# A change to a kernel

A Trainium2 kernel in raw Bass. Each change is traced through the code before it is run; then its result is given, and at the end why.

## The inputs

From the reference program:

~~~python
D_MODEL = 1024
BATCH = 1
SEQ = 256
DEPTH = 1
MIX_WIDTH = D_MODEL
SGU_GROUPS = 4
SGU_CH = D_MODEL // 8
SGU_WIDTH = SGU_GROUPS * SGU_CH
CHUNK = 128
DIFF_HEADS = 4
DIFF_QK_DIM = D_MODEL // 16
DIFF_V_DIM = 2 * DIFF_QK_DIM
DIFF_QK_WIDTH = DIFF_HEADS * 2 * DIFF_QK_DIM
DIFF_WIDTH = DIFF_HEADS * DIFF_V_DIM
Q_BLOCK = 128
IN_WIDTH = 2 * SGU_WIDTH + 2 * DIFF_QK_WIDTH + DIFF_WIDTH
MEM_LEN = 256
MEM_HEADS = 4
MEM_HEAD_DIM = D_MODEL // MEM_HEADS
MEM_WIDTH = MEM_HEADS * MEM_HEAD_DIM
N_GROUPS = 4
EXPERTS_PER_GROUP = 8
N_EXPERTS = N_GROUPS * EXPERTS_PER_GROUP
TOP_K = 2
D_EXPERT = D_MODEL // 2
EXPERT_BLOCK = 128
RMS_EPS = 1e-6
LN_EPS = 1e-5
N_MIXERS = 2
ATT_HEADS = 8
ATT_HEAD_DIM = D_MODEL // ATT_HEADS
MOBA_BLOCK = 256
MOBA_TOPK = 3
MOBA_QUERY_CHUNK = 32
MLSTM_HEADS = 8
MLSTM_DV = D_MODEL // MLSTM_HEADS
MLSTM_DQK = MLSTM_DV // 2
MLSTM_CHUNK = 64
GATE_SOFTCAP = 15.0
D_FF = 4 * D_MODEL
N_ATTN_LAYERS = (DEPTH + N_MIXERS - 1) // N_MIXERS
def setup_inputs(seed=0):
    out = dict(first_inputs(seed))
    for name, value in second_inputs(seed + 1).items():
        if name != "x":
            out[name + "_2"] = value
    return out
def setup_inputs(seed=0):
    import zlib
    import numpy as np
    out = dict(_drawn_inputs(seed))
    spreads = {}
    factors = {'sgu_ln_b': 3.914,
     'lambda_k1': 4.558,
     'lambda_q2': 4.616,
     'norm_xq': 2.844,
     'norm_mem': 3.618,
     'b_router_group': 50.016,
     'b_router_expert': 30.916,
     'norm_ffn': 3.055}
    for name, (base, spread) in spreads.items():
        noise = np.random.default_rng([zlib.crc32(name.encode()), seed]).standard_normal(out[name].shape)
        drawn = base * np.exp(spread * noise) if base else spread * noise
        out[name] = __import__('jax').numpy.asarray(drawn.astype(out[name].dtype))
    for name, factor in factors.items():
        out[name] = (out[name] * factor).astype(out[name].dtype)
    return out
~~~

## The kernel

This version passes the check below. Parts that the changes do not touch are left out, as marked.

~~~python
import math
import concourse.bass as bass
# ... lines 3 to 8 stand in the diff
P = 128
PIECE = 4096
RING = 9
SLOTS = 64
NEG = -1.0e30
RMS_EPS = 1e-6
LN_EPS = 1e-5
class Steps:
    def __init__(self, nc, name):
        self.sem = nc.alloc_semaphore(name)
# ... lines 19 to 23 left out
class Handoffs:
    AHEAD = 3
    def __init__(self, nc, prefix):
        names = ("built", "gathered", "rows", "turned", "xT", "routeT", "gate_up", "silu", "hidden",
                 "hidden_turned", "hiddenT", "down", "y", "scattered")
        self.sems = {name: nc.alloc_semaphore(prefix + name) for name in names}
        for name in names:
            nc.gpsimd.sem_inc(self.sems[name], self.AHEAD)
    def wait(self, engine, name, experts):
        engine.wait_ge(self.sems[name], experts + self.AHEAD)
    def passed(self, name, instruction):
        instruction.then_inc(self.sems[name], 1)
def build_program(nc, a, out):
    _, S, D = a["x"].shape
    NH = S // P
    KC = D // P
    M = a["mem"].shape[1]
    GROUPS, CHUNK = a["sgu_b"].shape[1:]
    SGU = GROUPS * P
# ... lines 43 to 47 left out
    NE = a["w_router_expert"].shape[2]
# ... lines 49 to 51 left out
    DFF = a["w_up_2"].shape[2]
# ... lines 53 to 57 left out
    PE, DVE, SC, POOL, SP = nc.tensor, nc.vector, nc.scalar, nc.gpsimd, nc.sync
    pe, dve, act, pool = Steps(nc, "pe_steps"), Steps(nc, "dve_steps"), Steps(nc, "act_steps"), Steps(nc, "pool_steps")
    waited = {}
    def wait(engine, *steps):
        for s in steps:
            if s is None:
                continue
            sem, value = s
            key = (id(engine), id(sem))
# ... lines 67 to 74 stand in the diff
    alibi = nc.alloc_sbuf_tensor("alibi", [P, S], F32)
    iota = nc.alloc_sbuf_tensor("iota", [P, P], F32)
    gains = nc.alloc_sbuf_tensor("gains", [P, 6, KC], F32)
    small = nc.alloc_sbuf_tensor("small", [P, 128], F32)
    pos = nc.alloc_sbuf_tensor("pos", [P, NH, NE + 1], F32)
    wts = nc.alloc_sbuf_tensor("wts", [P, NH, NE + 1], F32)
    spill_flag = nc.alloc_sbuf_tensor("spill_flag", [1, 1], I32)
    banks = [nc.alloc_psum_tensor(f"bank{i}", [P, 512], F32) for i in range(8)]
    bank_free = [None] * 8
    def tok(t):
        return t[:, :].rearrange("p (h n) -> p h n", h=NH)
    def chunks(t):
        return t[:, :].rearrange("p (c t) -> p c t", t=S)
    X, XN, XT = tok(arena[0]), tok(arena[1]), chunks(arena[2])
    slot_sem = [nc.alloc_semaphore(f"slot{i}") for i in range(RING)]
    released = []
    def slot(p):
        s = p % RING
        return ring[:, s * PIECE:(s + 1) * PIECE]
    def landed(p):
        return (slot_sem[p % RING], 16 * (p // RING + 1))
# ... lines 96 to 102 left out
    first = [cols(w_in, 2 * SGU), cols(w_in, 2 * SGU + 512), cols(w_in, 2 * SGU + 1024), cols(w_in, SGU), cols(w_in, 0),
             natural(w_out, 0), natural(w_out, 512),
             cols(w_kv, 0), cols(w_kv, 512), cols(w_q, 0), cols(w_q, 512), cols(w_kv, 1024), cols(w_kv, 1536),
             natural(w_om, 0), natural(w_om, 512)]
    P_OUT, P_KM, P_QM, P_VM, P_OM = 5, 7, 9, 11, 13
    NFIRST = len(first)
    w_qkv, w_o2, w_up2, w_down2 = a["attn_w_qkv_2"][0], a["attn_w_o_2"][0], a["w_up_2"][0], a["w_down_2"][0]
# ... lines 110 to 117 stand in the diff
    def W8(p):
        return slot(p).rearrange("p (c n) -> p c n", c=KC)
    loads = {}
    def load(name, dst, src, engine=SC):
        if name not in loads:
            loads[name] = [nc.alloc_semaphore("load_" + name), 0]
# ... lines 124 to 133 stand in the diff
    sgu_raw = arena[6][:, 0:512].rearrange("p (g s) -> p g s", g=GROUPS)
    sgu_wT = arena[5][:, 1024:1536].rearrange("p (g t) -> p g t", g=GROUPS)
    sgu_bias = arena[6][0:1, 512:1024]
    lam_rows = arena[6][:, 1024:1024 + 4 * DQK].rearrange("p (i n) -> p i n", i=4)
    subln = small[:, 0:1]
    load("sgu", sgu_raw, a["sgu_w"][0].rearrange("g t s -> t g s"), SP)
    for half, name in enumerate(("sgu_ln_g", "sgu_ln_b")):
        load("sgu", bc[:, 512 * half:512 * (half + 1)], a[name].rearrange("l g c -> l (g c)").partition_broadcast(P)
             .rearrange("q l n -> q (l n)"), SP)
    sgu_in = load("sgu", sgu_bias, a["sgu_b"].rearrange("l g c -> l (g c)"), SP)
# ... lines 144 to 152 left out
    wait(POOL, pool_const)
# ... lines 154 to 157 left out
    wait(POOL, al0)
# ... lines 159 to 163 left out
    rotating = [8]
    def next_bank():
        b = turn[0] % rotating[0]
        turn[0] += 1
        wait(PE, bank_free[b])
        return b
    def rsqrt(v, *ready):
        wait(POOL, *ready)
        return pool(POOL.tensor_tensor(v, v, minus_half[:, 0:v.shape[1]], ALU.pow))
    def inverse_rms(parts, squares, stat, *ready):
        in_psum = len(ready) and ready[0] == "psum"
        ready = ready[1:] if in_psum else ready
        wait(SC, *ready)
# ... lines 177 to 183 left out
        else:
            wait(DVE, *ready)
# ... lines 186 to 189 left out
        return rsqrt(stat[:, 0:1], v)
    def normalise(dst, src, col, ready):
        done = []
        for h in range(NH):
            stat = small[:, col + 2 * h:col + 2 * h + 2]
            parts = [src[:, h, 0:512], src[:, h, 512:1024]]
            sqr = dst[:, h, :] if dst is not src else XN[:, h, :]
            r = inverse_rms(parts, sqr, stat, *ready[h])
            wait(DVE, r)
            wait(SC, r)
# ... lines 200 to 206 stand in the diff
        for h in range(NH):
            wait(PE, *ready[h])
            steps = []
            for c4 in range(2):
                b = next_bank()
# ... lines 212 to 225 stand in the diff
                steps.append(e)
                bank_free[b] = e
            done.append(steps)
        return done
    def both(steps):
        return [t for half in steps for t in half]
    def token_major(lhs, p, h, *ready):
        wait(PE, landed(p), *ready)
        b = next_bank()
        w = W8(p)
        for k in range(KC):
            last = PE.matmul(banks[b][:, :], lhs[:, k, h * P:(h + 1) * P], w[:, k, :], start=k == 0, stop=k == KC - 1)
        return b, pe(last)
    def transposed(rhs, p, pair, *ready):
        wait(PE, landed(p), *ready)
        b = next_bank()
        w = W8(p)
        for n in range(2):
            o = (2 * pair + n) * P
            for k in range(KC):
                last = PE.matmul(banks[b][:, n * S:(n + 1) * S], w[:, k, o:o + P], rhs[:, k, :],
                                 start=k == 0, stop=k == KC - 1)
        return b, pe(last)
    def evacuate(dst, b, step, *free, scale=1.0, func=None, on_act=True):
        if on_act:
            wait(SC, step, *free)
            bank_free[b] = act(SC.activation(dst, banks[b][:, :], func or ACT.Copy, scale=scale))
        else:
            wait(DVE, step, *free)
            bank_free[b] = dve(DVE.tensor_scalar(dst, banks[b][:, :], scale, None, ALU.mult))
        return bank_free[b]
    def release(step):
        released.append(step)
        p = len(released) - 1 + RING
        if p < NFIRST:
            wait(SP, step)
            load_piece(p, first[p])
    def attention(units, scores, soften, turn, apply, fillers):
        fillers = list(fillers)
        for u in range(units + 3):
# ... lines 266 to 272 left out
            if 0 <= u - 3 < units:
# ... lines 274 to 276 left out
    NSETS = 4
    set_free = [None] * NSETS
    def scratch(u):
        i = u % NSETS
        return arena[1][:, 512 * i:512 * (i + 1)]
    def stats(u):
# ... lines 283 to 289 stand in the diff
    kT = arena[4][:, 1024:2048].rearrange("p (g t) -> p g t", t=S)
    for piece, dst, scale in ((Z_Q, qT, float(DQK) ** -0.5), (Z_K, kT, 1.0)):
        for pair in range(2):
            b, s = transposed(XT, piece, pair, *xT)
            qk_done = evacuate(dst[:, 2 * pair:2 * pair + 2, :].rearrange("p g t -> p (g t)"), b, s, scale=scale)
        release(s)
    lam = small[:, 40:44]
    lam_tmp = arena[6][:, 1024 + 4 * DQK:1024 + 6 * DQK].rearrange("p (i n) -> p i n", i=2)
# ... lines 298 to 309 left out
    done = {}
    def fill_values(h):
        b, s = token_major(XT, Z_VAL, h)
        done["values"] = evacuate(vv[:, h, :], b, s, on_act=False)
        if h == NH - 1:
            release(s)
    def fill_v(h):
        b, s = token_major(XT, Z_V, h)
        done["v", h] = evacuate(v[:, h, :], b, s, func=ACT.Gelu)
        if h == NH - 1:
            release(s)
    def fill_u(pair):
        b, s = transposed(XT, Z_U, pair)
        done["u"] = evacuate(uT[:, 2 * pair:2 * pair + 2, :].rearrange("p g t -> p (g t)"), b, s, func=ACT.Gelu)
        if pair:
            release(s)
    def fill_sgu_weights():
        wait(PE, sgu_in)
# ... lines 328 to 331 left out
        wait(POOL, copied)
# ... lines 333 to 343 left out
    def diff_scores(u):
        qb, h = divmod(u, DH)
        nk = (qb + 1) * P
        wait(PE, qk_done)
# ... lines 348 to 353 left out
    def diff_soften(u):
# ... lines 355 to 358 left out
        wait(DVE, score_step[u], alibi_ready, set_free[u % NSETS], *xn_turned)
# ... lines 360 to 386 left out
        bank_free[b] = turn_step[u] = act(SC.activation(scratch(u)[:, 256:256 + (qb + 1) * P],
                                                        banks[b][:, 0:(qb + 1) * P], ACT.Copy))
    def diff_apply(u):
        qb, h = divmod(u, DH)
        aT = scratch(u)[:, 256:512].rearrange("p (k q) -> p k q", q=P)
        wait(PE, turn_step[u], done["values"])
        if h == 0:
            wait(PE, bank_free[7])
# ... lines 395 to 400 left out
        wait(SC, set_free[u % NSETS], o_turned[0])
# ... lines 402 to 408 left out
        bank_free[7] = w3
        wait(DVE, w3)
        w3 = dve(DVE.tensor_scalar(ost, ost, 1.0 / P, RMS_EPS, ALU.mult, ALU.add))
        wait(DVE, rsqrt(ost, w3))
# ... lines 413 to 415 left out
    def diff_mix(qb):
        wait(PE, done["o", qb])
        b = next_bank()
        for h in range(DH):
            last = PE.transpose(banks[b][:, h * P:(h + 1) * P], o_sb[:, h, :], ident[:, :])
        o_turned[0] = pe(last)
        wait(SC, o_turned[0], subln_ready, neg_lam_ready)
        done["diff", qb] = act(SC.activation(mixedT[:, 4:8, qb * P:(qb + 1) * P],
                                             banks[b][:, :].rearrange("p (h t) -> p h t", t=P), ACT.Copy,
# ... lines 425 to 464 stand in the diff
    for n in range(NH):
        b = next_bank()
        for g in range(GROUPS):
            o = banks[b][:, g * P:(g + 1) * P]
            PE.matmul(o, v[:, n, g * P:(g + 1) * P], sgu_wT[:, g, :], start=True, stop=False)
            last = PE.matmul(o, ones[0:1, :], sgu_bias[0:1, g * P:(g + 1) * P], start=False, stop=True)
        sp_banks.append((b, pe(last)))
    diff_mix(1)
    for n, (b, s) in enumerate(sp_banks):
        wait(DVE, sp_banks[-1][1], done["sgu_raw_read"])
        bank_free[b] = dve(DVE.tensor_tensor(mixedT[:, 0:4, n * P:(n + 1) * P],
                                             banks[b][:, :].rearrange("p (g t) -> p g t", g=GROUPS),
                                             uT[:, :, n * P:(n + 1) * P], ALU.mult))
        mixed_sgu.append(bank_free[b])
    rotating[0] = 8
# ... lines 480 to 485 stand in the diff
            steps = []
            for half in range(2):
                b, s = token_major(lhs, first_piece + half, h, *ready)
                wait(DVE, s)
                xs = X[:, h, 512 * half:512 * (half + 1)]
                bank_free[b] = dve(DVE.tensor_tensor(xs, banks[b][:, :], xs, ALU.add))
                steps.append(bank_free[b])
                if h == NH - 1:
                    release(s)
            wrote.append(steps)
# ... lines 496 to 502 left out
    scaled = normalise(XN, X, 16, [(*x1[h], *both(scaled_m)) for h in range(NH)])
    for j in range(2):
        for pair in range(2):
# ... lines 506 to 509 left out
    xT = both(transpose_gained(XT, XN, G_XQ, (), scaled))
    qmT = chunks(arena[6])
    for j in range(2):
        for pair in range(2):
# ... lines 514 to 534 left out
    def mem_soften(h):
# ... lines 536 to 543 left out
        wait(SC, t, set_free[h % NSETS], *xn_turned)
# ... lines 545 to 547 left out
        bank_free[b] = t
# ... lines 549 to 561 left out
    def mem_apply(h):
        pT = scratch(h).rearrange("p (k q) -> p k q", q=S)
        wait(PE, turn_step[h], done["vm", h // 2])
# ... lines 565 to 571 left out
        done["om"] = evacuate(omT[:, 2 * h:2 * h + 2, :].rearrange("p c t -> p (c t)"), b, set_free[h % NSETS],
                              qm_done, on_act=False)
    attention(MH, mem_scores, mem_soften, mem_turn, mem_apply,
              [lambda: fill_vm(0, 0), lambda: fill_vm(0, 1), lambda: fill_vm(1, 0), lambda: fill_vm(1, 1)])
    x2, om_read = project_out(omT, P_OM, done["om"])
# ... lines 577 to 579 left out
    wait(SC, *set_free)
# ... lines 581 to 583 left out
    router_in = load("router", rb[:, NG:NR], a["b_router_expert"].partition_broadcast(P).rearrange("q l n -> q (l n)"))
    wait(POOL, *set_free)
    tri = arena[3][:, 384:512]
    tri0 = pool(POOL.memset(tri, 1.0))
    wait(POOL, tri0)
    tri_ready = pool(POOL.affine_select(out=tri, in_=tri, compare_op=ALU.is_gt, fill=0.0, base=0, pattern=[[1, P]],
                                        channel_multiplier=-1))
    rank = arena[3][:, 512:544]
    rank_ready = pool(POOL.iota(rank, pattern=[[-1, NE]], base=NE, channel_multiplier=0,
                                allow_small_or_imprecise_dtypes=True))
# ... lines 594 to 600 stand in the diff
                             start=k == 0, stop=k == KC - 1)
    s = pe(last)
# ... lines 603 to 608 stand in the diff
    el = tile3(688, EPG)
    tmp = tile3(704, NE)
    m1, m2, e2, den = tile3(768, 1), tile3(770, 1), tile3(772, 1), tile3(774, 1)
    hot1, hot2, el2 = tile3(784, EPG), tile3(800, EPG), tile3(816, EPG)
    wsel, asel = tile3(832, EPG), tile3(848, EPG)
    assigned, weight = tile3(864, NE), tile3(928, NE)
    def V(ins, *ready):
# ... lines 616 to 623 left out
    bank_free[b] = (dve.sem, dve.count)
# ... lines 625 to 644 left out
    V(DVE.scalar_tensor_tensor(out=el2, in0=hot1, scalar=-3.0e38, in1=el, op0=ALU.mult, op1=ALU.add))
# ... lines 646 to 656 left out
    V(DVE.tensor_tensor(wsel, wsel, el2, ALU.add))
    V(DVE.tensor_tensor(asel, hot1, hot2, ALU.add))
    for h in range(NH):
        for dst, sel in ((assigned, asel), (weight, wsel)):
            V(DVE.tensor_tensor(dst[:, h, :].rearrange("p (g e) -> p g e", g=NG),
                                sel[:, h, :].unsqueeze(1).to_broadcast([P, NG, EPG]),
                                hot_g[:, h, :].unsqueeze(2).to_broadcast([P, NG, EPG]), ALU.mult))
    V(DVE.memset(pos[:, :, NE:NE + 1], -1.0))
# ... lines 665 to 671 stand in the diff
    PE.matmul(banks[b][:, 2 * NE:3 * NE], ones[:, :], assigned[:, 0, :], start=True, stop=False)
    s = pe(PE.matmul(banks[b][:, 2 * NE:3 * NE], ones[:, :], assigned[:, 1, :], start=False, stop=True))
    wait(DVE, s)
    place = pos[:, :, 0:NE]
    V(DVE.tensor_scalar(place, banks[b][:, 0:2 * NE].rearrange("p (h n) -> p h n", h=NH), 1.0, None, ALU.add))
    V(DVE.tensor_tensor(place, place, assigned, ALU.mult))
    V(DVE.tensor_scalar(place, place, -1.0, None, ALU.add))
# ... lines 679 to 685 stand in the diff
    E3 = arena[3]
    ROWS = arena[4][:, 0:512]
    XTE = arena[4][:, 512:1024]
    SILU = arena[4][:, 1024:1024 + DE // JT]
    HID = arena[4][:, 1280:1280 + DE // JT]
    HT = arena[4][:, 1536:2048]
    YS = arena[5][:, 0:NY]
    ONEHOT = arena[5][:, 512:512 + 3 * NH * SLOTS].rearrange("p (j h s) -> p j h s", j=3, h=NH)
    ROUTE = arena[5][:, 1024:1024 + 3 * NH * P].rearrange("p (j h s) -> p j h s", j=3, h=NH)
    ROUTET = arena[6][:, 0:3 * NH * P].rearrange("p (j h t) -> p j h t", j=3, h=NH)
    SP_IOTA = arena[6][:, 1024:1024 + P]
    hn = XN.rearrange("t h (p c) -> t h c p", c=KC)
    gain_ffn = gains[:, G_FFN, :]
    HCH = DE // JT // P
# ... lines 700 to 713 stand in the diff
        for h in range(NH):
            DVE.tensor_scalar(ONEHOT[:, j, h, :], places[:, 0:SLOTS], pos[:, h, bass.ds(e, 1)], None, ALU.is_equal)
        for h in range(NH):
            last = DVE.tensor_scalar(ROUTE[:, j, h, :], places[:, :], pos[:, h, bass.ds(e, 1)], wts[:, h, bass.ds(e, 1)],
                                     ALU.is_equal, ALU.mult)
        q.passed("built", last)
    def gather(q, n, j):
        q.wait(PE, "built", n + 1)
        q.wait(PE, "xT", n)
# ... lines 723 to 748 left out
    def routeT_out(q, n, j, scattered):
        q.wait(SC, "turned", n + 1)
        q.wait(SC, "scattered", scattered)
        q.passed("routeT", SC.activation(ROUTET[:, j, :, :].rearrange("p h t -> p (h t)"), MISC[:, 0:NH * P],
                                         ACT.Copy))
    def gate_up(q, n, w):
        q.wait(PE, "xT", n + 1)
# ... lines 756 to 764 left out
    def silu_out(q, n):
        q.wait(SC, "gate_up", n + 1)
# ... lines 767 to 779 left out
    def hiddenT_out(q, n):
        q.wait(SC, "hidden_turned", n + 1)
        q.wait(SC, "down", n)
        q.passed("hiddenT", SC.activation(HT[:, 0:HCH * P], MISC[:, 256:256 + HCH * P], ACT.Copy))
    def down(q, n, w):
# ... lines 785 to 795 left out
    def y_out(q, n):
        q.wait(DVE, "down", n + 1)
        q.wait(DVE, "scattered", n)
        q.passed("y", DVE.tensor_copy(YS, DN[:, 0:NY]))
    def scatter(q, n, j, halves, signal=True):
        q.wait(PE, "y", n + 1)
        q.wait(PE, "routeT", n + 1)
        for h in halves:
            for t in range(JT):
                o = (t * NY) % 512
                last = PE.matmul(ACC[2 * h + t * NY // 512][:, o:o + NY],
                                 ROUTET[t * SLOTS:(t + 1) * SLOTS, j, h, :], YS[t * SLOTS:(t + 1) * SLOTS, :],
                                 start=False, stop=True, tile_position=(t * SLOTS, 0), skip_group_check=True)
        if signal:
            q.passed("scattered", last)
# ... lines 811 to 820 stand in the diff
        p = NFIRST + 3 * n0 + part
        return slot_sem[p % RING], 16 * (p // RING + 1) + 16 * i
    q = Handoffs(nc, "moe_")
    def step(n, n0, i, route_next=True, scatter_prev=True, build_next=True):
        w = (NFIRST + 3 * n0) % RING
# ... lines 826 to 831 left out
        for part in (0, 1):
            PE.wait_ge(*weights_of(n0, i, part))
# ... lines 834 to 845 left out
            scatter(q, n - 1, (j + 2) % 3, (1,))
        PE.wait_ge(*weights_of(n0, i, 2))
        down(q, n, w)
# ... lines 849 to 863 stand in the diff
    rows_out(q, 0)
    turn_rows(q, 0, 0, 0)
    xT_out(q, 0)
    routeT_out(q, 0, 0, 0)
    step(0, 0, 0, scatter_prev=False)
    ROUNDS = (NE - 2) // 3
    assert NE == 2 + 3 * ROUNDS
    with nc.Fori(0, ROUNDS) as i:
        for j in range(3):
            expert_stream(i * 3 + (2 + j), 2 + j)
# ... lines 874 to 883 stand in the diff
    SPILL_W = 3
    passes = S // SLOTS - 1
    with nc.If(spill > 0):
        for engine in engines:
            q.wait(engine, "scattered", NE)
        for m in range(passes):
            if m:
                sq.wait(DVE, "built", m * NE)
            DVE.tensor_scalar(SP_IOTA, iota[:, :], float(SLOTS * (m + 1)), None, ALU.add).then_inc(spill_iota_sem, 1)
            DVE.wait_ge(spill_iota_sem, m + 1)
            with nc.Fori(0, NE) as e:
                n = e + m * NE
                sq.wait(SP, "down", n)
                expert_loads(e, SPILL_W, spill_sem)
# ... lines 898 to 905 left out
                gate_up(sq, n, SPILL_W)
                silu_out(sq, n)
                hidden_out(sq, n)
                turn_hidden(sq, n, n + 1)
                hiddenT_out(sq, n)
                PE.wait_ge(spill_sem[2], (n + 1) * 16)
                down(sq, n, SPILL_W)
                y_out(sq, n)
# ... lines 914 to 935 stand in the diff
        wait(DVE, r, gain_in)
        steps = []
        for j in range(2):
            b = bank_of(h, j)
            steps.append(dve(into(b, h, j, stat[:, 0:1])))
            bank_free[b] = steps[-1]
        return steps
    moe_out = (q.sems["scattered"], NE + q.AHEAD)
    def final_row(b, h, j, r):
        o = slice(512 * j, 512 * (j + 1))
        return DVE.scalar_tensor_tensor(out=X[:, h, o], in0=banks[b][:, :], scalar=r, in1=bc[:, o], op0=ALU.mult,
                                        op1=ALU.mult)
    x3 = [gained_rms(h, lambda h, j: 2 * h + j, final_row, final_in, moe_out) for h in range(NH)]
    for b in range(4, 8):
# ... lines 950 to 973 stand in the diff
        wait(PE, qk_done)
        b = score_banks[h] = next_bank()
        for qb in range(NH):
            nk = (qb + 1) * P
            last = PE.matmul(banks[b][:, qb * S:qb * S + nk], q2T[:, h, qb * P:(qb + 1) * P], k2T[:, h, 0:nk],
                             start=True, stop=True)
        score_step[h] = pe(last)
    def own_soften(h):
        b = score_banks[h]
        sc = scratch(h).rearrange("p (q k) -> p q k", q=NH)
        s_ps = banks[b][:, :].rearrange("p (q k) -> p q k", q=NH)
        st = stats(h)
        wait(DVE, score_step[h], set_free[h % NSETS], *xn_turned)
# ... lines 987 to 990 left out
        bank_free[b] = t
# ... lines 992 to 1008 left out
    def own_turn(h):
# ... lines 1010 to 1012 left out
        PE.transpose(banks[b][:, 0:P], sc[:, 0:P], ident[:, :])
        PE.transpose(banks[b][:, P:2 * P], sc[:, S:S + P], ident[:, :])
        t = pe(PE.transpose(banks[b][:, 2 * P:3 * P], sc[:, S + P:S + 2 * P], ident[:, :]))
        wait(SC, t)
        turn_step[h] = bank_free[b] = act(SC.activation(sc[:, 0:3 * P], banks[b][:, 0:3 * P], ACT.Copy))
    def own_apply(h):
        pT = scratch(h)
        wait(PE, turn_step[h], done["v2", h // 4])
        b = next_bank()
# ... lines 1022 to 1029 stand in the diff
        o = slice(512 * j, 512 * (j + 1))
        return DVE.scalar_tensor_tensor(out=XN[:, h, o], in0=banks[b][:, :], scalar=r, in1=bc[:, o], op0=ALU.mult,
                                        op1=ALU.mult)
    def post_norm(h, bank_of, gain_in, *ready):
        normed = gained_rms(h, bank_of, post_row, gain_in, *ready)
        steps = []
        for j in range(2):
            o = slice(512 * j, 512 * (j + 1))
# ... lines 1038 to 1084 stand in the diff
            o = slice(512 * j, 512 * (j + 1))
            wait(SP, x_ready[h][j])
            SP.dma_start(out[0, h * P:(h + 1) * P, o], X[:, h, o]).then_inc(stored, 16)
    SP.wait_ge(stored, 16 * NH * 2)
INPUTS = ("x", "mem", "norm_mix", "w_in", "sgu_ln_g", "sgu_ln_b", "sgu_w", "sgu_b", "lambda_q1", "lambda_k1",
          "lambda_q2", "lambda_k2", "diff_subln", "w_out", "norm_xq", "norm_mem", "w_q_mem", "w_kv_mem", "w_o_mem",
          "norm_ffn", "w_router_group", "b_router_group", "w_router_expert", "b_router_expert", "w_gate", "w_up",
          "w_down", "norm_final", "norm_mix_pre_2", "norm_mix_post_2", "norm_ffn_pre_2", "norm_ffn_post_2", "w_up_2",
# ... lines 1093 to 1105 left out
~~~

## The check

Each version is built for the chip and then run in the instruction-level simulator with its race detector on. The run must end, and the outputs must be finite and agree with the reference within bounds. A version can fail by a data race, a semaphore race, a deadlock, NaN or inf, wrong values, a read of memory that it has not written, or a refusal by the build. The simulator fills memory that was never written with NaN and refuses most reads of bytes that still belong to an earlier tile. The race detector takes semaphore waits and drains, with what follows from them, as order. Queue order serves between TensorE's matmuls and transposes, except in the row-tile case below; on another engine it does not order a compute instruction's write after an earlier compute instruction's read, whatever the distance. It also counts as data races, when nothing orders them, two engines on one PSUM bank and 32-partition quadrant, reads included; two matmuls from different row tiles of one tiling mode into one bank and quadrant; and two Pool instructions in which different Q7 cores both read or both write the same 16 partitions, the cores being counted from each operand's start partition. A wait on an engine's compute instruction covers its earlier compute instructions. Most reads of SBUF or PSUM bytes last written under another tensor's name are refused, padding included.

## Change 1, to the kernel above

~~~diff
--- before.py
+++ after.py
@@ -3,6 +3,7 @@
 from concourse import mybir
 F32 = mybir.dt.float32
 I32 = mybir.dt.int32
+F32R = mybir.dt.float32r
 ALU = mybir.AluOpType
 ACT = mybir.ActivationFunctionType
 AX = mybir.AxisListType.X
@@ -67,8 +68,12 @@
             if waited.get(key, 0) < value:
                 engine.wait_ge(sem, value)
                 waited[key] = value
+    at = -(-nc.sbuf_base // 32) * 32
     ring = nc.alloc_sbuf_tensor("ring", [P, RING * PIECE], F32)
     arena = [nc.alloc_sbuf_tensor(f"arena{i}", [P, 2048], F32) for i in range(7)]
+    arena_at = at + RING * PIECE * 4
+    def rounded(name, n, offset):
+        return nc.alloc_sbuf_tensor_at(name, [P, n], F32R, offset=offset)
     bc = nc.alloc_sbuf_tensor("gain_rows", [P, 1024], F32)
     ident = nc.alloc_sbuf_tensor("ident", [P, P], F32)
     ones = nc.alloc_sbuf_tensor("ones", [P, P], F32)
@@ -110,8 +115,7 @@
     second = ([cols(w_qkv, 512 * i) for i in range(6)] + [natural(w_o2, 0), natural(w_o2, 512)]
               + [cols(w_up2, 512 * i) for i in range(DFF // 512)]
               + [w_down2.rearrange("(c p) n -> p c n", p=P)[:, 4 * i:4 * i + 4, :] for i in range(DFF // 512)])
-    P_SECOND = NFIRST + 3 * NE
-    P_QKV, P_O2, P_UP, P_DOWN = P_SECOND, P_SECOND + 6, P_SECOND + 8, P_SECOND + 8 + DFF // 512
+    S_Q, S_K, S_V, S_O2, S_UP, S_DOWN = 0, 2, 4, 6, 8, 8 + DFF // 512
     def load_piece(p, src):
         n = src.shape[2]
         SP.dma_start(slot(p).rearrange("p (c n) -> p c n", n=n), src).then_inc(slot_sem[p % RING], 16)
@@ -124,10 +128,14 @@
         loads[name][1] += 16
         engine.dma_start(dst, src).then_inc(loads[name][0], 16)
         return (loads[name][0], loads[name][1])
+    G_MIX, G_XQ, G_MEM, G_FFN, G_PRE2, G_FFN2 = range(6)
+    def load_gain(load_name, i, name):
+        return load(load_name, gains[:, i, :], a[name][0].rearrange("(p c) -> p c", c=KC))
+    gain_mix_in = load_gain("gain_mix", G_MIX, "norm_mix")
     x_in = [load(f"x{h}", X[:, h, :], a["x"][0, h * P:(h + 1) * P, :], SP) for h in range(NH)]
-    G_MIX, G_XQ, G_MEM, G_FFN, G_PRE2, G_FFN2 = range(6)
-    for i, name in enumerate(("norm_mix", "norm_xq", "norm_mem", "norm_ffn", "norm_mix_pre_2", "norm_ffn_pre_2")):
-        gains_in = load("gains", gains[:, i, :], a[name][0].rearrange("(p c) -> p c", c=KC))
+    for i, name in ((G_XQ, "norm_xq"), (G_MEM, "norm_mem"), (G_FFN, "norm_ffn"), (G_PRE2, "norm_mix_pre_2"),
+                    (G_FFN2, "norm_ffn_pre_2")):
+        gains_in = load_gain("gains", i, name)
     for p in range(4):
         load_piece(p, first[p])
     vv = arena[5][:, 0:1024].rearrange("p (h n) -> p h n", h=NH)
@@ -200,7 +208,8 @@
             done.append([dve(DVE.tensor_scalar(dst[:, h, 0:512], parts[0], stat[:, 0:1], None, ALU.mult)),
                          act(SC.activation(dst[:, h, 512:1024], parts[1], ACT.Copy, scale=stat[:, 0:1]))])
         return done
-    def transpose_gained(dst, src, gain, free, ready):
+    def transpose_gained(dst, src, gain, free, ready, low=None, gain_in=None):
+        gain_in = gain_in or gains_in
         s = src.rearrange("t h (p c) -> t h c p", c=KC)
         wait(PE, ident_ready)
         done = []
@@ -212,14 +221,27 @@
                 for c in range(4):
                     last = PE.transpose(banks[b][:, c * P:(c + 1) * P], s[:, h, 4 * c4 + c, :], ident[:, :])
                 t = pe(last)
-                if c4:
-                    wait(SC, t, gains_in, *free)
+                if low is not None:
+                    wait(SC, t, gain_in, *free)
+                    for c in range(4):
+                        k = 4 * c4 + c
+                        e = act(SC.activation(dst[:, k, h * P:(h + 1) * P], banks[b][:, c * P:(c + 1) * P], ACT.Copy,
+                                              scale=gains[:, gain, k:k + 1]))
+                    wait(DVE, e)
+                    for c in range(4):
+                        k = 4 * c4 + c
+                        o = slice(h * P, (h + 1) * P)
+                        e = dve(DVE.scalar_tensor_tensor(out=low[:, k, o], in0=banks[b][:, c * P:(c + 1) * P],
+                                                         scalar=gains[:, gain, k:k + 1], in1=dst[:, k, o].bitcast(F32),
+                                                         op0=ALU.mult, op1=ALU.subtract))
+                elif c4:
+                    wait(SC, t, gain_in, *free)
                     for c in range(4):
                         k = 4 * c4 + c
                         e = act(SC.activation(dst[:, k, h * P:(h + 1) * P], banks[b][:, c * P:(c + 1) * P], ACT.Copy,
                                               scale=gains[:, gain, k:k + 1]))
                 else:
-                    wait(DVE, t, gains_in, *free)
+                    wait(DVE, t, gain_in, *free)
                     e = dve(DVE.tensor_tensor(dst[:, 0:4, h * P:(h + 1) * P],
                                               banks[b][:, :].rearrange("p (c t) -> p c t", c=4),
                                               gains[:, gain, 0:4].unsqueeze(2).to_broadcast([P, 4, P]), ALU.mult))
@@ -283,7 +305,7 @@
         i = u % NSETS
         return small[:, 48 + 8 * i:56 + 8 * i]
     scaled = normalise(XN, X, 16, [(t,) for t in x_in])
-    xT = both(transpose_gained(XT, XN, G_MIX, (), scaled))
+    xT = both(transpose_gained(XT, XN, G_MIX, (), scaled, gain_in=gain_mix_in))
     uT = arena[3][:, 0:1024].rearrange("p (g t) -> p g t", t=S)
     v = arena[3][:, 1024:2048].rearrange("p (h n) -> p h n", h=NH)
     qT = arena[4][:, 0:1024].rearrange("p (g t) -> p g t", t=S)
@@ -425,40 +447,36 @@
                                              scale=small[:, 1:2]))
         bank_free[b] = done["diff", qb]
     vg = v.rearrange("p h (g c) -> p (h g) c", g=GROUPS)
-    sq = XT.rearrange("p c t -> p (c t)")[:, 0:1024].rearrange("p (g c) -> p g c", c=P)
-    mean = small[:, 24:32]
+    BN, BA = DVE.BN_STATS_DIM, DVE.BN_AGGR_DIM
+    G8 = NH * GROUPS
+    moments = arena[6][:, 1536:1536 + G8 * BN].rearrange("p (g s) -> p g s", s=BN)
+    mean_var = arena[6][:, 1664:1664 + G8 * BA].rearrange("p (g s) -> p g s", s=BA)
     var = small[:, 32:40]
-    G8 = NH * GROUPS
-    def each(t):
-        return t.unsqueeze(2).to_broadcast([P, G8, P])
-    def per_half(row):
-        return row.unsqueeze(1).to_broadcast([P, NH, SGU])
-    def sgu_norm():
-        wait(DVE, done["v", 0], done["v", 1])
-        n = dve(DVE.tensor_reduce(mean, vg, AX, ALU.add))
-        wait(DVE, n)
-        n = dve(DVE.tensor_scalar(mean, mean, 1.0 / P, None, ALU.mult))
-        wait(DVE, n)
-        n = dve(DVE.tensor_tensor(vg, vg, each(mean), ALU.subtract))
-        wait(DVE, n, done["u"])
-        n = dve(DVE.tensor_tensor(sq, vg, vg, ALU.mult))
-        wait(DVE, n)
-        n = dve(DVE.tensor_reduce(var, sq, AX, ALU.add))
-        wait(DVE, n)
-        n = dve(DVE.tensor_scalar(var, var, 1.0 / P, LN_EPS, ALU.mult, ALU.add))
-        wait(DVE, rsqrt(var, n), sgu_in)
-        n = dve(DVE.tensor_tensor(vg, vg, each(var), ALU.mult))
-        wait(DVE, n)
-        n = dve(DVE.tensor_tensor(v, v, per_half(bc[:, 0:512]), ALU.mult))
-        wait(DVE, n)
-        done["vn"] = dve(DVE.tensor_tensor(v, v, per_half(bc[:, 512:1024]), ALU.add))
-    def last_u():
-        fill_u(1)
-        sgu_norm()
-    rotating[0] = 7
+    def sgu_norm(n):
+        gs = range(n * GROUPS, (n + 1) * GROUPS)
+        wait(DVE, done["v", n])
+        for g in gs:
+            t = dve(DVE.bn_stats(moments[:, g, :], vg[:, g, :]))
+        wait(DVE, t)
+        for g in gs:
+            t = dve(DVE.bn_aggr(mean_var[:, g, :], moments[:, g, :]))
+        vs = var[:, n * GROUPS:(n + 1) * GROUPS]
+        wait(DVE, t)
+        t = dve(DVE.tensor_scalar(vs, mean_var[:, n * GROUPS:(n + 1) * GROUPS, 1], LN_EPS, None, ALU.add))
+        wait(DVE, rsqrt(vs, t))
+        for g in gs:
+            t = dve(DVE.tensor_scalar(vg[:, g, :], vg[:, g, :], mean_var[:, g, 0:1], var[:, g:g + 1], ALU.subtract,
+                                      ALU.mult))
+        wait(POOL, t, sgu_in)
+        t = pool(POOL.tensor_tensor(v[:, n, :], v[:, n, :], bc[:, 0:512], ALU.mult))
+        wait(POOL, t)
+        done["vn"] = pool(POOL.tensor_tensor(v[:, n, :], v[:, n, :], bc[:, 512:1024], ALU.add))
+    def v_and_norm(h):
+        fill_v(h)
+        sgu_norm(h)
     attention(NH * DH, diff_scores, diff_soften, diff_turn, diff_apply,
-              [lambda: fill_values(0), lambda: fill_values(1), lambda: fill_v(0), lambda: fill_v(1),
-               lambda: fill_u(0), last_u, fill_sgu_weights])
+              [lambda: fill_values(0), lambda: fill_values(1), lambda: v_and_norm(0),
+               lambda: v_and_norm(1), lambda: fill_u(0), lambda: fill_u(1), fill_sgu_weights])
     mixed_sgu = []
     sp_banks = []
     wait(PE, done["vn"], done["sgu_w"], sgu_in, done["u"])
@@ -480,6 +498,10 @@
     memX = tok(arena[3])
     wait(SC, *mixed_sgu)
     mem_in = [load(f"mem{h}", memX[:, h, :], a["mem"][0, h * P:(h + 1) * P, :]) for h in range(NH)]
+    def gain_row(name, src, *free):
+        wait(SC, *free)
+        return load(name, bc[:, :], src.partition_broadcast(P).rearrange("q l n -> q (l n)"))
+    final_in = gain_row("norm_final", a["norm_final"].rearrange("(l n) -> l n", l=1), done["vn"])
     def project_out(lhs, first_piece, *ready):
         wrote = []
         for h in range(NH):
@@ -594,7 +616,10 @@
     scaled = normalise(XN, X, 16, [(*x2[h], *set_free) for h in range(NH)])
     xT = both(transpose_gained(XT, XN, G_FFN, (om_read,), scaled))
     wait(PE, router_in, *xT)
-    b = next_bank()
+    ACC = banks[0:4]
+    for b in range(8):
+        wait(PE, bank_free[b])
+    b = 4
     for h in range(NH):
         for k in range(KC):
             last = PE.matmul(banks[b][:, h * 64:h * 64 + NR], XT[:, k, h * P:(h + 1) * P], wr[:, k, :],
@@ -603,6 +628,12 @@
     R = arena[3]
     def tile3(at, n):
         return R[:, at:at + NH * n].rearrange("p (h n) -> p h n", h=NH)
+    wait(PE, *both(x2))
+    for h in range(NH):
+        for j in range(2):
+            last = PE.matmul(ACC[2 * h + j][:, :], ident[:, :], X[:, h, 512 * j:512 * (j + 1)], start=True, stop=True,
+                             skip_group_check=True)
+    residual_in = pe(last)
     logits = tile3(560, NR)
     top, gate_g = tile3(640, 1), tile3(642, 1)
     eg, hot_g, pick = tile3(656, NG), tile3(664, NG), tile3(672, NG)
@@ -665,7 +696,7 @@
     V(DVE.memset(wts[:, :, NE:NE + 1], 0.0))
     weights_ready = V(DVE.tensor_copy(wts[:, :, 0:NE], weight))
     wait(PE, weights_ready, tri_ready)
-    b = next_bank()
+    b = 5
     PE.matmul(banks[b][:, 0:NE], tri, assigned[:, 0, :], start=True, stop=True)
     PE.matmul(banks[b][:, NE:2 * NE], tri, assigned[:, 1, :], start=True, stop=False)
     PE.matmul(banks[b][:, NE:2 * NE], ones[:, :], assigned[:, 0, :], start=False, stop=True)
@@ -679,7 +710,8 @@
     V(DVE.tensor_reduce(den[:, 0, :], banks[b][:, 2 * NE:3 * NE], AX, ALU.max))
     routed = V(DVE.tensor_scalar(spill_flag[:, :], den[0:1, 0, :], float(SLOTS), None, ALU.is_gt))
     bank_free[b] = routed
-    ACC = banks[0:4]
+    for engine in (PE, DVE, SC):
+        wait(engine, routed)
     GATH, GU, DN, MISC = banks[4:8]
     NGU = 2 * DE // JT
     NY = D // JT
@@ -700,14 +732,6 @@
     CPT = KC // JT
     wait(DVE, om_read)
     wait(SC, om_read)
-    for b in range(8):
-        wait(PE, bank_free[b])
-    wait(PE, *both(x2))
-    for h in range(NH):
-        for j in range(2):
-            last = PE.matmul(ACC[2 * h + j][:, :], ident[:, :], X[:, h, 512 * j:512 * (j + 1)], start=True, stop=True,
-                             skip_group_check=True)
-    residual_in = pe(last)
     wait(DVE, iota_ready)
     def build(q, e, j, places, turned):
         q.wait(DVE, "turned", turned)
@@ -811,10 +835,12 @@
     w_gate = a["w_gate"][0].rearrange("e (p c) n -> e p (c n)", c=KC)
     w_up = a["w_up"][0].rearrange("e (p c) n -> e p (c n)", c=KC)
     w_down = a["w_down"][0].rearrange("e (c p) n -> e p c n", p=P)
-    def expert_loads(e, w, sems):
+    def expert_loads(e, w, sems, before_down=None):
         for i, src in enumerate((w_gate, w_up)):
             SP.dma_start(ring[:, (w + i) * PIECE:(w + i + 1) * PIECE],
                          src[bass.ds(e, 1), :, :].rearrange("o p n -> (o p) n")).then_inc(sems[i], 16)
+        if before_down:
+            before_down()
         SP.dma_start(ring[:, (w + 2) * PIECE:(w + 3) * PIECE].rearrange("p (c n) -> p c n", n=D),
                      w_down[bass.ds(e, 1), :, :, :].rearrange("o p c n -> (o p) c n")).then_inc(sems[2], 16)
     def weights_of(n0, i, part):
@@ -849,15 +875,20 @@
         y_out(q, n)
     def expert_stream(n, n0, *read):
         w = (NFIRST + 3 * n0) % RING
+        sems = [slot_sem[w], slot_sem[w + 1], slot_sem[w + 2]]
         if read:
             wait(SP, *read)
+            expert_loads(n, w, sems)
         else:
             q.wait(SP, "gate_up", n - 2)
-            q.wait(SP, "down", n - 2)
-        expert_loads(n, w, [slot_sem[w], slot_sem[w + 1], slot_sem[w + 2]])
+            expert_loads(n, w, sems, lambda: q.wait(SP, "down", n - 2))
     expert_stream(0, 0, *released[NFIRST - RING:NFIRST - RING + 3])
     expert_stream(1, 1, *released[NFIRST - RING + 3:NFIRST - RING + 6])
     wait(SP, *released[NFIRST - RING + 6:NFIRST - RING + 9])
+    engines = (PE, DVE, SC, POOL, SP)
+    for engine in engines:
+        wait(engine, routed)
+    spill = nc.values_load(spill_flag[0:1, 0:1], min_val=0, max_val=1)
     build(q, 0, 0, iota, 0)
     build(q, 1, 1, iota, 0)
     gather(q, 0, 0)
@@ -874,10 +905,6 @@
             step(i * 3 + (1 + j), 1 + j, i)
     step(NE - 1, NE - 1, 0, route_next=False, build_next=False)
     scatter(q, NE - 1, (NE - 1) % 3, (0, 1))
-    engines = (PE, DVE, SC, POOL, SP)
-    for engine in engines:
-        wait(engine, routed)
-    spill = nc.values_load(spill_flag[0:1, 0:1], min_val=0, max_val=1)
     sq = Handoffs(nc, "spill_")
     spill_sem = [nc.alloc_semaphore(f"spill_weights{i}") for i in range(3)]
     spill_iota_sem = nc.alloc_semaphore("spill_iota")
@@ -914,22 +941,83 @@
                 scatter(sq, n, 0, (0, 1))
         for engine in engines:
             sq.wait(engine, "scattered", passes * NE)
-    released2 = []
-    def release2(step=None):
-        released2.append(step)
-        k = len(released2) - 1 + RING
-        if k < len(second):
-            wait(SP, step)
-            load_piece(P_SECOND + k, second[k])
-    for k in range(RING):
-        if k % 3 == 0:
-            q.wait(SP, "gate_up", NE - 2 + k // 3)
-            q.wait(SP, "down", NE - 2 + k // 3)
-        load_piece(P_SECOND + k, second[k])
-    def gain_row(name, src, *free):
-        wait(SC, *free)
-        return load(name, bc[:, :], src.partition_broadcast(P).rearrange("q l n -> q (l n)"))
-    final_in = gain_row("norm_final", a["norm_final"].rearrange("(l n) -> l n", l=1), done["vn"])
+    FIRST2, RING2 = 3, 4
+    slot2_sem = [nc.alloc_semaphore(f"slot2_{i}") for i in range(RING2)]
+    UNIT = PIECE // 2
+    w_parts = [[rounded(f"w_{part}{i}", UNIT, at + (4 * i + 2 * k) * UNIT * 2) for k, part in enumerate(("high", "low"))]
+               for i in range(2)]
+    SLOT2_AT = at + 2 * PIECE * 4
+    xT_parts = [chunks(rounded("xT_high", 2048, arena_at + 2 * 8192)), chunks(rounded("xT_low", 2048, SLOT2_AT))]
+    o_parts = [chunks(rounded("o_high", 2048, arena_at + 6 * 8192)), chunks(rounded("o_low", 2048, SLOT2_AT + 8192))]
+    hidden_parts = [rounded("hidden_high", 8192, arena_at + 3 * 8192), rounded("hidden_low", 8192, at + 7 * PIECE * 4)]
+    def slot2(k):
+        return ring[:, (FIRST2 + k % RING2) * PIECE:(FIRST2 + k % RING2 + 1) * PIECE]
+    def load_second(k):
+        n = second[k].shape[2]
+        SP.dma_start(slot2(k).rearrange("p (c n) -> p c n", n=n), second[k]).then_inc(slot2_sem[k % RING2], 16)
+    for k in range(RING2):
+        q.wait(SP, "gate_up", NE - 2 + k // 3)
+        q.wait(SP, "down", NE - 2)
+        load_second(k)
+    BY_COLUMNS, BY_ROWS = range(2)
+    units = [(k, half, BY_COLUMNS if k < S_V or S_UP <= k < S_DOWN else BY_ROWS)
+             for k in range(len(second)) for half in range(2)]
+    unit_split, unit_read = [], []
+    def split_unit():
+        n = len(unit_split)
+        if n == len(units):
+            return
+        k, half, kind = units[n]
+        src = slot2(k)
+        if kind == BY_COLUMNS:
+            src = src.rearrange("p (c n) -> p c n", c=KC)[:, :, 256 * half:256 * (half + 1)]
+        else:
+            src = src[:, UNIT * half:UNIT * (half + 1)].rearrange("p (c n) -> p c n", c=KC)
+        high, low = [t[:, :].rearrange("p (c n) -> p c n", c=KC) for t in w_parts[n % 2]]
+        wait(SC, (slot2_sem[k % RING2], 16 * (k // RING2 + 1)))
+        if n >= 2:
+            wait(SC, unit_read[n - 2])
+        else:
+            q.wait(SC, "scattered", NE)
+        rounded_step = act(SC.activation(high, src, ACT.Copy))
+        wait(DVE, rounded_step)
+        unit_split.append(dve(DVE.tensor_tensor(low, src, high.bitcast(F32), ALU.subtract)))
+        if half and k + RING2 < len(second):
+            wait(SP, unit_split[-1])
+            load_second(k + RING2)
+    def next_unit():
+        n = len(unit_read)
+        while len(unit_split) < min(n + 2, len(units)):
+            split_unit()
+        wait(PE, unit_split[n])
+        return w_parts[n % 2]
+    def three(out, lhs, rhs, first, last):
+        (lh, ll), (rh, rl) = lhs, rhs
+        PE.matmul(out, lh, rh, start=first, stop=False, skip_group_check=True)
+        PE.matmul(out, lh, rl, start=False, stop=False, skip_group_check=True)
+        return PE.matmul(out, ll, rh, start=False, stop=last, skip_group_check=True)
+    def transposed2(x):
+        w = [t[:, :].rearrange("p (c n) -> p c n", c=KC) for t in next_unit()]
+        b = next_bank()
+        for n in range(2):
+            for k in range(KC):
+                last = three(banks[b][:, n * S:(n + 1) * S], [t[:, k, n * P:(n + 1) * P] for t in w],
+                             [t[:, k, :] for t in x], k == 0, k == KC - 1)
+        unit_read.append(pe(last))
+        return b, unit_read[-1]
+    def by_rows2(x, out_banks, closing, n_rows, first_row):
+        w = [t[:, :].rearrange("p (c n) -> p c n", c=n_rows) for t in next_unit()]
+        steps = []
+        for h in range(NH):
+            for j in range(UNIT // n_rows // 512):
+                for c in range(n_rows):
+                    f = first_row + c
+                    last = three(banks[out_banks[h][j]][:, :], [t[:, f, h * P:(h + 1) * P] for t in x],
+                                 [t[:, c, 512 * j:512 * (j + 1)] for t in w], f == 0,
+                                 closing and c == n_rows - 1)
+            steps.append(pe(last))
+        unit_read.append(steps[-1])
+        return steps
     def gained_rms(h, bank_of, into, gain_in, *ready):
         stat = small[:, 16 + 2 * h:18 + 2 * h]
         r = inverse_rms([banks[bank_of(h, j)][:, :] for j in range(2)], XN[:, h, :], stat, "psum", *ready)
@@ -950,24 +1038,22 @@
         bank_free[b] = x3[0][0]
     mix_post_in = gain_row("mix_post", a["norm_mix_post_2"], *both(x3))
     scaled = normalise(XN, X, 20, x3)
-    xT = both(transpose_gained(XT, XN, G_PRE2, (x3[0][0],), scaled))
-    q2T, k2T, v2, o2T = chunks(arena[3]), chunks(arena[4]), tok(arena[5]), chunks(arena[6])
+    xT = both(transpose_gained(xT_parts[0], XN, G_PRE2, (x3[0][0],), scaled, low=xT_parts[1]))
+    q2T, k2T, v2 = chunks(arena[3]), chunks(arena[4]), tok(arena[5])
     DH2 = D // H2
-    piece = P_QKV
+    wait(PE, *xT)
     for dst, scale in ((q2T, float(DH2) ** -0.5), (k2T, 1.0)):
-        for j in range(2):
-            for pair in range(2):
-                b, s = transposed(XT, piece, pair, *xT)
-                c = 4 * j + 2 * pair
-                qk_done = evacuate(dst[:, c:c + 2, :].rearrange("p c t -> p (c t)"), b, s, x3[0][0], scale=scale)
-            release2(s)
-            piece += 1
-    P_V2 = piece
-    def fill_v2(j, h):
-        b, s = token_major(XT, P_V2 + j, h)
-        done["v2", j] = evacuate(v2[:, h, 512 * j:512 * (j + 1)], b, s, on_act=False)
-        if h == NH - 1:
-            release2(s)
+        for c in range(0, KC, 2):
+            b, s = transposed2(xT_parts)
+            qk_done = evacuate(dst[:, c:c + 2, :].rearrange("p c t -> p (c t)"), b, s, x3[0][0], scale=scale)
+    v_banks = {}
+    def fill_v2(j, half):
+        if half == 0:
+            v_banks[j] = [[next_bank()] for _ in range(NH)]
+        steps = by_rows2(xT_parts, v_banks[j], half == 1, 4, 4 * half)
+        if half:
+            for h in range(NH):
+                done["v2", j] = evacuate(v2[:, h, 512 * j:512 * (j + 1)], v_banks[j][h][0], steps[h], on_act=False)
     slopes2 = [2.0 ** (-8.0 * (i + 1) / H2) for i in range(H2)]
     xn_turned = xT
     def own_scores(h):
@@ -1022,8 +1108,11 @@
         hd = slice(h * DH2, (h + 1) * DH2)
         PE.matmul(banks[b][:, 0:S], v2[:, 0, hd], pT[:, 0:S], start=True, stop=False)
         set_free[h % NSETS] = pe(PE.matmul(banks[b][:, P:S], v2[:, 1, hd], pT[:, S:S + P], start=False, stop=True))
+        high, low = [t[:, h, :] for t in o_parts]
         wait(SC, set_free[h % NSETS])
-        done["o2"] = bank_free[b] = act(SC.activation(o2T[:, h, :], banks[b][:, 0:S], ACT.Copy))
+        rounded_step = act(SC.activation(high, banks[b][:, 0:S], ACT.Copy))
+        wait(DVE, rounded_step)
+        done["o2"] = bank_free[b] = dve(DVE.tensor_tensor(low, banks[b][:, 0:S], high.bitcast(F32), ALU.subtract))
     attention(H2, own_scores, own_soften, own_turn, own_apply,
               [lambda: fill_v2(0, 0), lambda: fill_v2(0, 1), lambda: fill_v2(1, 0), lambda: fill_v2(1, 1)])
     def post_row(b, h, j, r):
@@ -1038,47 +1127,42 @@
             wait(DVE, normed[j])
             steps.append(dve(DVE.tensor_tensor(X[:, h, o], X[:, h, o], XN[:, h, o], ALU.add)))
         return steps
-    used, x4 = {}, []
-    for h in range(NH):
-        for j in range(2):
-            used[h, j], s = token_major(o2T, P_O2 + j, h, done["o2"])
-            if h == NH - 1:
-                release2(s)
-        x4.append(post_norm(h, lambda h, j: used[h, j], mix_post_in, s, *set_free))
-    o2_read = s
+    wait(PE, done["o2"])
+    o_banks = [[next_bank() for _ in range(2)] for _ in range(NH)]
+    for j in range(2):
+        for half in range(2):
+            steps = by_rows2(o_parts, [[o_banks[h][j]] for h in range(NH)], half == 1, 4, 4 * half)
+    x4 = [post_norm(h, lambda h, j: o_banks[h][j], mix_post_in, steps[h], *set_free) for h in range(NH)]
+    o2_read = steps[-1]
     ffn_post_in = gain_row("ffn_post", a["norm_ffn_post_2"], *both(x4))
+    hidden_done = []
     scaled = normalise(XN, X, 20, x4)
-    xT = both(transpose_gained(XT, XN, G_FFN2, (), scaled))
-    def hidden2(f, n=1):
-        return arena[3 + f // 8][:, (f % 8) * S:(f % 8 + n) * S]
-    for j in range(DFF // 512):
-        for pair in range(2):
-            b, s = transposed(XT, P_UP + j, pair, *xT)
-            f = 4 * j + 2 * pair
-            wait(SC, o2_read)
-            t = evacuate(hidden2(f, 2), b, s, func=ACT.Relu)
-            wait(DVE, t)
-            squared = dve(DVE.tensor_tensor(hidden2(f, 2), hidden2(f, 2), hidden2(f, 2), ALU.mult))
-        release2(s)
-    out_banks = [next_bank() for _ in range(4)]
-    wait(PE, squared)
-    NDOWN = DFF // 512
-    down_done = {}
-    for j in range(NDOWN):
-        wait(PE, landed(P_DOWN + j))
-        w = slot(P_DOWN + j).rearrange("p (c n) -> p c n", n=D)
-        for h in range(NH):
-            for half in range(2):
-                for k in range(4):
-                    last = PE.matmul(banks[out_banks[2 * h + half]][:, :], hidden2(4 * j + k)[:, h * P:(h + 1) * P],
-                                     w[:, k, 512 * half:512 * (half + 1)], start=j == 0 and k == 0,
-                                     stop=j == NDOWN - 1 and k == 3, skip_group_check=True)
-            half_done = pe(last)
-            if j == NDOWN - 1:
-                down_done[h] = half_done
-        release2(half_done)
-    x_ready = [post_norm(h, lambda h, j: out_banks[2 * h + j], ffn_post_in, down_done[h])
-               for h in range(NH)]
+    xT = both(transpose_gained(xT_parts[0], XN, G_FFN2, (), scaled, low=xT_parts[1]))
+    wait(PE, *xT)
+    for f in range(0, DFF // P, 2):
+        b, s = transposed2(xT_parts)
+        o = slice(f * S, (f + 2) * S)
+        u = f // 2 % 2
+        relu, sqr = scratch(2 * u), scratch(2 * u + 1)
+        wait(SC, s, o2_read, *xT)
+        if f >= 4:
+            wait(SC, hidden_done[-2])
+        t = act(SC.activation(relu, banks[b][:, :], ACT.Relu))
+        wait(DVE, t)
+        t = dve(DVE.tensor_tensor(sqr, banks[b][:, :], relu, ALU.mult))
+        bank_free[b] = t
+        wait(SC, t)
+        rounded_step = act(SC.activation(hidden_parts[0][:, o], sqr, ACT.Copy))
+        wait(DVE, rounded_step)
+        hidden_done.append(dve(DVE.tensor_tensor(hidden_parts[1][:, o], sqr, hidden_parts[0][:, o].bitcast(F32),
+                                                 ALU.subtract)))
+    out_banks = [[next_bank() for _ in range(2)] for _ in range(NH)]
+    wait(PE, hidden_done[-1])
+    hid = [t[:, :].rearrange("p (f t) -> p f t", t=S) for t in hidden_parts]
+    NF = DFF // P
+    for f in range(0, NF, 2):
+        steps = by_rows2(hid, out_banks, f == NF - 2, 2, f)
+    x_ready = [post_norm(h, lambda h, j: out_banks[h][j], ffn_post_in, steps[h]) for h in range(NH)]
     stored = nc.alloc_semaphore("stored")
     for h in range(NH):
         for j in range(2):
~~~

### Trace

1. Hunks in order.
   - F32R is added, with `at`, `arena_at` and `rounded` (tensors aliasing `ring` and `arena`).
   - The `P_QKV` constants become `S_*` indices.
   - `load_gain` splits off a "gain_mix" semaphore.
   - `transpose_gained` gains `low` and `gain_in`.
   - The SGU norm becomes `bn_stats`/`bn_aggr` per half, with POOL gain and bias. `moments` and `mean_var` sit in `arena[6]` at 1536 and 1664. The hunk deletes `sq`, `mean`, `last_u` and `rotating[0] = 7`.
   - `final_in` moves earlier.
   - Router banks are fixed at 4 and 5, and the residual into ACC (banks 0-3) moves ahead of routing.
   - `expert_loads` gets `before_down`, and `values_load` moves before the experts.
   - The second layer is rewritten: 4 slots (3 to 6), split weights, three float32r products, o and hidden parts, and new down code.

2. Aliased space. UNIT is 2048 elements, 8192 bytes. `w_parts` start at 0, 8192, 16384 and 24576, so they fill slots 0-1. `xT_low` and `o_low` are at 32768 and 40960, inside slot 2. `hidden_low` begins at slot 7 and takes 32768 bytes, exactly slots 7-8. `hidden_high` covers arenas 3 to 6. Each is written under its own name before PE reads it, and slots 3-6 are loaded and read as `ring`. No stale-name read appears.

3. Does a second-layer load overwrite live expert weights? Experts 29, 30 and 31 use slots 3-5, 6-8 and 0-2. For k=0..2 the waits are gate_up 30 and down 30, which cover expert 29. For k=3 the wait is gate_up 31, and slot 6 holds expert 30's gate. The spill path ends with every engine waiting on `sq` "scattered". `q.wait(SC, "scattered", NE)` guards the first two unit writes.

4. Unit counts. Q/K give 8 units, V 4, O 4, up 16 and down 16, matching 24 pieces times 2. `next_unit` for n splits n+1, which waits on `unit_read[n-1]`, already appended. The reload of a slot waits on `unit_split[-1]`, a DVE step that itself waited on the ACT read. Every wait names something emitted earlier, so no cycle forms here.

5. FFN scratch. At f=4, `hidden_done[-2]` is iteration 0, which used the same relu/sqr pair. DVE's rewrite of `sqr` waits on the relu step, which waited on that. The write after read is ordered.

6. `expert_stream`: expert n reuses slots of expert n-3. The gate_up count n-2 precedes the gate/up loads, and down n-2 precedes the third load. Each reader is covered.

7. Router and ACC. PE waits on `bank_free[b]` for all eight banks, then uses bank 4 for logits and 0-3 for the residual. PE, DVE and SC wait on `routed` before GATH and GU reuse banks 4 and 5. Ordered.

8. SGU norm. Each `bn_aggr` follows `wait(DVE, t)`; `rsqrt` on POOL waits on t, and DVE waits on POOL. POOL waits on `t, sgu_in`, and its second op on the first. Whether `mixedT` overlaps `moments` rests on left-out lines.

9. Now the deleted line `rotating[0] = 7`. Before, it stood just ahead of the first `attention(...)`, and the later `rotating[0] = 8` restored the rotation. `next_bank` computes `b = turn[0] % rotating[0]`. With 7, it handed out banks 0-6 during attention and left bank 7 to `diff_apply`. The printed new code has `rotating = [8]` and no assignment of 7. Is bank 7 still private?

10. In `diff_apply`, `if h == 0: wait(PE, bank_free[7])` and later `bank_free[7] = w3` show bank 7 as the output bank of one query block, guarded only at head 0. Heads 1, 2 and 3 write with waits only on `turn_step[u]` and `done["values"]`. The matmul lines themselves are left out.

11. Count allocations. If lines left out take no bank before attention, four transposes take banks 0-3 and the Q/K projections 4-7, so attention starts at bank 0. Suppose that each unit takes one bank for scores and one for the turn; each printed projection filler takes one. The body of `attention` is left out. With scores, filler, then a turn two units behind: u=0 takes 0,1; u=1 takes 2,3; u=2 takes 4,5,6; u=3 takes 7,0,1; u=4 takes 2,3,4; u=5 takes 5,6,7. The exact trip may shift, but eight units with at least two banks each pass bank 7 several times.

12. Follow u=5. Unit 3's transposes go into bank 7 while heads of block 0 are collected there. `next_bank` waits on `bank_free[7]`, which does not describe the heads written since, so the wait passes. The transposes overwrite head columns. ACT then reads bank 7 into `scratch(3)`. PE goes on to `diff_apply(2)`, h=2, waiting only for `turn_step[2]`, an ACT step before that read. So PE writes bank 7 with nothing ordering it after ACT's read.

13. Could another intruder be harmless? A score tile in bank 7 is read by DVE in `diff_soften`, and a head 1-3 apply does not wait for that unit's soften. A filler there is read by ACT or DVE, and only head 0 tests `bank_free[7]`. The Trainium skill's PSUM page says two engines on one bank and 32-partition quadrant collide even at different columns, reads included. Nothing printed closes this.

14. Remaining places. `v_banks` stay open over about one unit, three allocations or so, too few to wrap eight banks. `o_banks` and `out_banks` are four banks held while no other bank is handed out. `three` starts a group with one `start` and finishes it before the next half starts. `final_in` waits on `done["vn"]`, the last POOL step that reads `bc`, before overwriting `bc`.

15. Ranking. The lost reservation of bank 7 gives unordered PE-against-ACT/DVE accesses in the first attention, long before any output exists. The overwritten head sums would also spoil values, but that shows only at the end. The forecast is a data race on PSUM bank 7, with wrong values the alternative if the left-out order happens to hide the overlap.

Verdict before the run: it fails with a data race (chance of passing: 4 in 100).

### Result

The version failed with a data race.

~~~text
PsumBankConflict: PSUM bank conflict (core 0): PE WRITE(bank7) and the earlier DVE READ(bank7) both use PSUM bank 7, partitions 0-31, and nothing orders them: the earlier instruction is DVE instruction #73 and engine PE is only synchronized with DVE instructions through #55.
Prior Instruction I-430 : DVE TensorScalarPtr out=[dt.float32@arena1_set+256:[[2048, 128], [1, 256]]] in=[dt.float32@alibi_set:[[256, 128], [1, 256]], 0.25, dt.float32@bank7_set:[[512, 128], [1, 256]]] op0=AluOpType.mult reverse0=False op1=AluOpType.add reverse1=False apply_transpose=False is_tensor_scalar_addr=False is_scalar_tensor_tensor=True is_tensor_tensor_scan=False negate_second_output=False  update:S[dve_steps]++1
Current Instruction I-468 :  PE Matmult wait:S[act_steps]>=29 out=[dt.float32@bank7_set+128:[[512, 128], [1, 128]]] in=[dt.float32@arena5_set+128:[[2048, 128], [1, 128]], dt.float32@arena1_set+768:[[2048, 128], [1, 128]]] start_tensor_calc=True stop_tensor_calc=True tile_size=(128, 128) tile_position=(0, 0)  update:S[pe_steps]++1
~~~

## Trying a fix

Step 9 names the deleted `rotating[0] = 7`; step 13 describes the printed clash. I-430 is DVE's soften read of a score tile in bank 7 (`arena1_set+256`, slope 0.25: unit 4); I-468 is `diff_apply(1)` at bank 7, column 128. Bank 7 must leave the rotation again.

~~~diff
--- before.py
+++ after.py
@@ -475,4 +475,5 @@
         fill_v(h)
         sgu_norm(h)
+    rotating[0] = 7
     attention(NH * DH, diff_scores, diff_soften, diff_turn, diff_apply,
               [lambda: fill_values(0), lambda: fill_values(1), lambda: v_and_norm(0),
~~~

With `rotating[0]` at 7, `next_bank` yields only banks 0 to 6 until the printed `rotating[0] = 8`, so scores, turns and fillers cannot enter bank 7, and the head 0 wait covers its last reader. The SGU norm takes no bank, so its rewrite is untouched. The risk lies in faults that the early stop hid: `moments` in `arena[6]`, the aliased float32r tensors, and the rewritten second layer. Those printed waits appear complete. Chance of passing: 80 in 100.

The patched version passed the check.

The pass confirms that reserving bank 7 through the first `attention(...)` cures the race, in the simulator only, since the patched version was not run on a chip. It restores one deleted line and adds no further wait. It gives up only the eighth bank of the rotation in that phase; the rest of the change stays. That "the head 0 wait covers its last reader" rests partly on left-out lines, because the step first stored in `w3` is not printed.

## Why change 1 failed

Two engines may not use one PSUM bank and 32-partition quadrant at once, reads included, even at other columns; the check and the Trainium skill's PSUM page both say so. Before the change, `rotating[0] = 7` kept bank 7 out of `next_bank`, so heads 1 to 3 needed no bank test. The page reports an error and wrong data, so a chip run would be harmed if the accesses overlap.

The trace in hindsight. Steps 9 and 10 decided it, and step 13 described the reported kind of pair.

Step 11 has "u=4 takes 2,3,4", but unit 4's scores were in bank 7. Its count was conditional, since the body of `attention` is left out, and it gave each unit one bank for scores where `diff_scores` takes two; step 12 inherits it: its pair, ACT's read of unit 3's transposes against `diff_apply(2)`, is not the reported one.

Step 14's "about one unit" for `v_banks` also rests on the left-out `attention` body. Its sentence that `three` finishes a group "before the next half starts" holds for `transposed2` only: `by_rows2` leaves its groups open until a later unit passes `closing`. The patched version's pass settles, for the simulator, the doubts left open in steps 8 and 14.

To carry over. When a change removes or moves a line that limits a rotating PSUM bank allocator, check every place that uses a fixed bank number: whether each of its accesses, not only the first of a group, is ordered with the rotation's uses of that bank, and whether the rotation can write over values there that are still to be read.
